# A change to a kernel

A Trainium2 kernel in Tile. Each change is traced through the code before it is run; then its result is given, and at the end why.

## The inputs

From the reference program:

~~~python
D_MODEL = 2048
BATCH = 1
SEQ = 256
DEPTH = 1
CHUNK = 64
HEAD_DIM = 128
D_MIX = D_MODEL
W_A = 6 * HEAD_DIM
W_B = 6 * HEAD_DIM
N_POOL_GROUPS = 4
POOL_WINDOWS = (2, 4, 8, 16)
G_C = HEAD_DIM
W_C = N_POOL_GROUPS * G_C
D_IN_TOT = 3 * W_A + 2 * W_B + W_C
K_SHORT = 3
K_CONFORMER = 31
K_FFN = 3
D_FF = 5632
RMS_EPS = 1e-6
LN_EPS = 1e-5
kernel_name = "hybrid_conv_pool_streaming_trunk"
_drawn_inputs = setup_inputs
def setup_inputs(seed: int = 0) -> dict:
    key = jax.random.key(seed)
    ks = jax.random.split(key, 20)
    f32 = jnp.float32
    nrm = lambda k, shape, scale: jax.random.normal(k, shape, f32) * scale
    gain = lambda k, shape: 1.0 + 0.05 * jax.random.normal(k, shape, f32)
    return {
        "x": jax.random.normal(ks[0], (BATCH, SEQ, D_MODEL), f32),
        "norm_mix_pre": gain(ks[1], (DEPTH, D_MODEL)),
        "norm_mix_post": gain(ks[2], (DEPTH, D_MODEL)),
        "norm_ffn_pre": gain(ks[3], (DEPTH, D_MODEL)),
        "norm_ffn_post": gain(ks[4], (DEPTH, D_MODEL)),
        "w_in": nrm(ks[5], (DEPTH, D_MODEL, D_IN_TOT), D_MODEL ** -0.5),
        "conv_a_w": nrm(ks[6], (DEPTH, K_SHORT, W_A), K_SHORT ** -0.5),
        "conv_b_w": nrm(ks[7], (DEPTH, K_CONFORMER, W_B), K_CONFORMER ** -0.5),
        "conv_b_bias": nrm(ks[8], (DEPTH, W_B), 0.01),
        "ln_b_gain": gain(ks[9], (DEPTH, W_B)),
        "ln_b_bias": nrm(ks[10], (DEPTH, W_B), 0.01),
        "pool_w": nrm(ks[11], (DEPTH, N_POOL_GROUPS, G_C, G_C), G_C ** -0.5),
        "pool_scale": 1.0 + 0.1 * jax.random.normal(ks[12], (DEPTH, W_C), f32),
        "w_out": nrm(ks[13], (DEPTH, D_MIX, D_MODEL), D_MIX ** -0.5),
        "w_up": nrm(ks[14], (DEPTH, D_MODEL, 2 * D_FF), D_MODEL ** -0.5),
        "conv_ffn_w": nrm(ks[15], (DEPTH, K_FFN, 2 * D_FF), K_FFN ** -0.5),
        "conv_ffn_bias": nrm(ks[16], (DEPTH, 2 * D_FF), 0.01),
        "w_down": nrm(ks[17], (DEPTH, D_FF, D_MODEL), D_FF ** -0.5),
    }
def setup_inputs(seed=0):
    import zlib
    import numpy as np
    out = dict(_drawn_inputs(seed))
    spreads = {}
    factors = {'conv_b_bias': 6.861, 'ln_b_gain': 2.693, 'ln_b_bias': 22.232, 'conv_ffn_bias': 6.916}
    for name, (base, spread) in spreads.items():
        noise = np.random.default_rng([zlib.crc32(name.encode()), seed]).standard_normal(out[name].shape)
        drawn = base * np.exp(spread * noise) if base else spread * noise
        out[name] = __import__('jax').numpy.asarray(drawn.astype(out[name].dtype))
    for name, factor in factors.items():
        out[name] = (out[name] * factor).astype(out[name].dtype)
    return out
~~~

## The kernel

This version passes the check below.

~~~python
from contextlib import ExitStack
import concourse.bass as bass
import concourse.tile as tile
from concourse import mybir
from concourse.masks import make_identity
from concourse._compat import with_exitstack
F32 = mybir.dt.float32
F32R = mybir.dt.float32r
BF16 = mybir.dt.bfloat16
AF = mybir.ActivationFunctionType
ALU = mybir.AluOpType
P = 128
T = 256
D = 2048
KD = D // P
N_HEADS = 6
N_POOL = 4
K_B = 31
KF = 44
RMS_EPS = 1e-6
LN_EPS = 1e-5
WINDOWS = (2, 4, 8, 16)
_FIELDS = [
    ("g_mix", KD), ("g_post", KD), ("g_ffn", KD), ("ca", 3 * N_HEADS), ("cb", K_B * N_HEADS),
    ("cbb", N_HEADS), ("lng", N_HEADS), ("lnb", N_HEADS), ("ps", N_POOL), ("cf", 3 * 2 * KF),
    ("cfb", 2 * KF),
]
_AT, _n = {}, 0
for _name, _w in _FIELDS:
    _AT[_name] = _n
    _n += _w
NV = _n
GROUP_IN, GROUP_OUT, GROUP_UP = 4, 8, 8
IN_PAIRS = (
    [("head", i, (18 + i, 24 + i)) for i in range(N_HEADS)]
    + [("pool", g, (30 + g, 31 + g)) for g in range(0, N_POOL, 2)]
    + [
        x
        for i in range(0, N_HEADS, 2)
        for x in (
            ("cv", i, (6 + i, 12 + i)),
            ("cv", i + 1, (7 + i, 13 + i)),
            ("b", i, (i, i + 1)),
        )
    ]
)
IN_ORDER = [m for _, _, pair in IN_PAIRS for m in pair]
OUT_ORDER = [12, 13, 14, 15] + list(range(0, 12))
UP_ORDER = [x for j in range(KF) for x in (j, KF + j)]
NATURAL = list(range(KF))
AHEAD = 4
POOL_TAPS = 8
PACE = {"head": 5, "pool": 4, "cv": 4, "b": 5}
@with_exitstack
def trunk_kernel(ctx: ExitStack, tc, xt, vec, g_row, pool_w, w_in, w_out, w_up, w_down, out):
    nc = tc.nc
    const = ctx.enter_context(tc.tile_pool(name="const", bufs=1))
    units = ctx.enter_context(tc.tile_pool(name="units", bufs=5))
    psum = ctx.enter_context(tc.tile_pool(name="psum", bufs=6, space=bass.MemoryType.PSUM))
    psmall = ctx.enter_context(tc.tile_pool(name="psmall", bufs=2, space=bass.MemoryType.PSUM))
    stat = ctx.enter_context(tc.tile_pool(name="stat", bufs=2))
    stream = (
        [w_in[i] for i in range(68)]
        + [w_out[i] for i in range(32)]
        + [w_up[i] for i in range(176)]
        + [w_down[i] for i in range(88)]
    )
    raws, parts = {}, {}
    pinned, loading = [False], [True]
    def pin(ins, where=pinned):
        if where[0]:
            tc.keep_in_program_order(ins)
    def cut(pieces):
        n = 1024 // pieces
        return [slice(c * n, (c + 1) * n) for c in range(pieces)]
    def load(i, pieces=1):
        raws[i] = units.tile([P, 1024], F32, tag="raw", bufs=4, name=f"raw{i}")
        for s in cut(pieces):
            pin(nc.sync.dma_start(raws[i][:, s], stream[i][:, s]), loading)
    def split_hi(i, pieces=1):
        if i not in raws:
            load(i)
        hi = units.tile([P, 1024], F32R, tag="whi", name=f"whi{i}")
        lo = units.tile([P, 1024], F32R, tag="wlo", name=f"wlo{i}")
        parts[i] = (hi, lo)
        for s in cut(pieces):
            pin(nc.scalar.activation(hi[:, s], raws[i][:, s], AF.Copy))
    def split_lo(i, pieces=1):
        raw = raws.pop(i)
        hi, lo = parts[i]
        for s in cut(pieces):
            pin(nc.vector.tensor_tensor(
                lo[:, s], raw[:, s], hi[:, s].bitcast(F32), ALU.subtract
            ))
    done = [0]
    def ahead(i, fn=None):
        todo = range(done[0], min(i + AHEAD + 1, len(stream)))
        done[0] = max(done[0], todo.stop)
        for j in todo:
            split_hi(j)
            if fn:
                fn()
                fn = None
            split_lo(j)
        if fn:
            fn()
    background, late = [], []
    clock, closed = [0], [False]
    def run_background(n):
        while n > 0 and background and not closed[0]:
            background.pop(0)()
            n -= 1
    def later(n, fn):
        late.append((clock[0] + n, fn))
    def tick():
        clock[0] += 1
        due = [e for e in late if e[0] <= clock[0]]
        for e in due:
            late.remove(e)
            e[1]()
    def finish_background():
        while background or late:
            run_background(len(background))
            if late:
                late.pop(0)[1]()
    xT = const.tile([P, KD, T], F32, name="xT")
    vec_sb = const.tile([P, NV], F32, name="vec_sb")
    n_first = 3 * KD
    def load_x(k, n):
        src = xt[k // 4][:, (k % 4) * T : (k % 4 + n) * T]
        pin(nc.sync.dma_start(xT[:, k : k + n].rearrange("p k t -> p (k t)"), src), loading)
    load_x(0, 1)
    nc.scalar.dma_start(vec_sb[:, :n_first], vec[:, :n_first])
    load(0, 2)
    load_x(1, 1)
    for c in range(1, 4):
        load_x(2 * c, 2)
        load(c)
    idle = const.tile([P, P], BF16, name="idle")
    nc.vector.memset(idle, 0.0)
    table = const.tile([P, 1], F32, name="table")
    nc.scalar.activation(table, idle[:, :1], AF.Copy)
    def keep_busy(n):
        warm = psum.tile([P, 512], F32, tag="mm", name="warm")
        for _ in range(n):
            tc.keep_in_program_order(
                nc.tensor.matmul(
                    warm, idle, idle[:, None, :].to_broadcast([P, 4, P]), start=True, stop=True
                )
            )
    keep_busy(10)
    def v(name, i):
        return vec_sb[:, _AT[name] + i : _AT[name] + i + 1]
    ones = const.tile([P, P], F32, name="ones")
    nc.gpsimd.memset(ones, 1.0)
    ident = const.tile([P, P], F32, name="ident")
    make_identity(nc, ident)
    mhalf = const.tile([P, 2], F32, name="mhalf")
    nc.gpsimd.memset(mhalf, -0.5)
    def rsqrt(ssq, n, count, eps, name):
        m = stat.tile([P, n], F32, tag=f"m{n}", name=f"m_{name}")
        pin(nc.vector.tensor_scalar(m, ssq, 1.0 / count, eps, ALU.mult, ALU.add))
        r = stat.tile([P, n], F32, tag=f"r{n}", name=f"r_{name}")
        nc.gpsimd.tensor_tensor(r, m, mhalf[:, :n], ALU.pow)
        return r
    def squares_by_token(parts_, name):
        ps = psmall.tile([P, 512], F32, tag="small", name=f"ss_{name}")
        cols = [(t, o) for t in parts_ for o in range(0, t.shape[-1], T)]
        for h in range(2):
            for n, (t, o) in enumerate(cols):
                nc.tensor.matmul(
                    ps[:, h : h + 1], t[:, o + h * P : o + (h + 1) * P], ones[:, :1],
                    start=(n == 0), stop=(n == len(cols) - 1),
                )
        return ps[:, :2]
    def token_rsqrt(parts_, count, eps, name):
        return rsqrt(squares_by_token(parts_, name), 2, count, eps, name)
    def over_partitions(r, name):
        ps = psmall.tile([P, 512], F32, tag="small", name=f"bc_{name}")
        for h in range(2):
            nc.tensor.matmul(
                ps[:, h * P : (h + 1) * P], r[:, h : h + 1].to_broadcast([P, P]), ident,
                start=True, stop=True,
            )
        return ps[:, :T]
    def product(ps, w_hi, w_lo, h, first, last):
        terms = ((w_hi, h[:, 0]), (w_hi, h[:, 1]), (w_lo, h[:, 0]))
        for n, (w, x) in enumerate(terms):
            nc.tensor.matmul(
                ps, w, x, start=first and n == 0, stop=last and n == 2, skip_group_check=True
            )
    def bank(name):
        return psum.tile([P, 2, T], F32, tag="mm", name=name)
    def mm_column(u0, ps, ht, opens, order=NATURAL):
        for h in range(2):
            ahead(u0 + h)
            whi, wlo = parts.pop(u0 + h)
            for kk in range(8):
                k = 8 * h + kk
                c = slice(kk * P, (kk + 1) * P)
                product(ps, whi[:, c], wlo[:, c], ht[:, order[k]], opens and k == 0, k == KD - 1)
            tick()
    def mm_pair(u0, name, ht, order=NATURAL, between=None):
        ps = bank(name)
        mm_column(u0, ps[:, 0], ht, True, order)
        if between:
            between()
        mm_column(u0 + 2, ps[:, 1], ht, False, order)
        return ps
    def mm_group(u0, name, ht, n, before, order=NATURAL):
        pss = [bank(f"{name}{m}") for m in range(n // 2)]
        rows = 8 // n
        for u in range(KD // rows):
            for kk in range(rows):
                before(rows * u + kk)
            ahead(u0 + u)
            whi, wlo = parts.pop(u0 + u)
            for kk in range(rows):
                k = rows * u + kk
                for m in range(n):
                    c = slice((kk * n + m) * P, (kk * n + m + 1) * P)
                    product(
                        pss[m // 2][:, m % 2], whi[:, c], wlo[:, c], ht[:, order[k]],
                        k == 0 and m % 2 == 0, k == KD - 1,
                    )
            tick()
        return pss
    def twice(t):
        return t[:, None, :].to_broadcast([P, 2, T])
    with tc.tile_pool(name="mix", bufs=1) as mix, tc.tile_pool(name="mixt", bufs=2) as mixt:
        h1 = const.tile([P, KD, 2, T], F32R, tag="ht", name="h1")
        sum_x = mix.tile([P, 512], F32, tag="sum", name="sum_x")
        def square_sum(src, total, first, name):
            sq = total
            if not first:
                sq = mixt.tile([P, 512], F32, tag="sq", name=name)
            pin(nc.scalar.activation(sq, src, AF.Square))
            if not first:
                nc.gpsimd.tensor_tensor(total, total, sq, ALU.add)
        def two(t, kg):
            return t[:, 2 * kg : 2 * kg + 2].rearrange("p k t -> p (k t)")
        def make_hi(k, ht, gain):
            pin(nc.scalar.activation(ht[:, k, 0], xT[:, k], AF.Copy, scale=v(gain, k)))
        def make_lo(k, ht, gain):
            pin(nc.vector.scalar_tensor_tensor(
                ht[:, k, 1], xT[:, k], v(gain, k), ht[:, k, 0].bitcast(F32),
                ALU.mult, ALU.subtract,
            ))
        def start(k):
            make_hi(k, h1, "g_mix")
            make_lo(k, h1, "g_mix")
            if k == 0:
                split_hi(0, 2)
                split_lo(0, 2)
                done[0] = 1
            kg = k // 2
            if k % 2:
                if 0 < kg < 5:
                    load_x(2 * kg + 6, 2)
                square_sum(two(xT, kg), sum_x, kg == 0, f"sqx{kg}")
        first = mm_group(0, "in", h1, GROUP_IN, start)
        edge = mix.tile([P, N_POOL, 16], F32, name="edge")
        for g, w in enumerate(WINDOWS):
            for t in range(w - 1):
                nc.gpsimd.memset(edge[:, g, t : t + 1], float(w) / (t + 1))
        pin(nc.sync.dma_start(vec_sb[:, n_first:], vec[:, n_first:]), loading)
        pw_sb = mix.tile([P, N_POOL, P], F32, name="pw_sb")
        pin(nc.sync.dma_start(pw_sb, pool_w.rearrange("g c d -> c g d")), loading)
        loading[0] = False
        y_t = mix.tile([P, KD, 2, T], F32R, name="y_t")
        yo = mix.tile([P, KD, T], F32, name="yo")
        glu6 = mix.tile([P, N_HEADS, T], F32, name="glu6")
        acc6 = mix.tile([P, N_HEADS, 2, T], F32, name="acc6")
        accp = mix.tile([P, 2, T], F32, name="accp")
        stats = {}
        def token_scales():
            bc = over_partitions(stats["rx"], "x")
            r_bc = mix.tile([P, T], F32, name="r_bc")
            nc.scalar.activation(r_bc, bc, AF.Copy)
            rr_bc = mix.tile([P, T], F32, name="rr_bc")
            nc.scalar.activation(rr_bc, bc, AF.Square)
            stats["r"], stats["rr"] = r_bc, rr_bc
        def keep(k, y):
            nc.scalar.activation(y_t[:, k, 0], y, AF.Copy)
            nc.vector.tensor_tensor(y_t[:, k, 1], y, y_t[:, k, 0].bitcast(F32), ALU.subtract)
        def tmp(name):
            return mixt.tile([P, T], F32, tag="t", bufs=7, name=name)
        heads = {}
        def head_glu(i, ps):
            vg = mixt.tile([P, 2, T], F32, tag="vg", name=f"vg{i}")
            nc.vector.tensor_tensor(vg, ps, twice(stats["r"]), ALU.mult)
            nc.scalar.activation(vg[:, 1], vg[:, 1], AF.Sigmoid)
            glu = glu6[:, i]
            nc.gpsimd.tensor_tensor(glu, vg[:, 0], vg[:, 1], ALU.mult)
            acc = [acc6[:, i, j] for j in range(2)]
            cb = lambda s: v("cb", (K_B - 1 - s) * N_HEADS + i)
            nc.scalar.activation(acc[0], glu, AF.Identity, scale=cb(0), bias=v("cbb", i))
            nc.scalar.activation(acc[1], glu, AF.Copy, scale=cb(1))
            def tap(s):
                a, o = acc[s % 2], s - s % 2
                nc.vector.scalar_tensor_tensor(
                    a[:, o:], glu[:, : T - o], cb(s), a[:, o:], ALU.mult, ALU.add
                )
            def close():
                nc.gpsimd.tensor_tensor(
                    acc[0][:, 1:], acc[0][:, 1:], acc[1][:, : T - 1], ALU.add
                )
            ap = accp[:, i % 2]
            base = K_B - POOL_TAPS
            def pool_tap(s):
                if s == base:
                    nc.scalar.activation(ap, glu, AF.Copy, scale=cb(s))
                    return
                o = s - base
                p = tmp(f"p{i}_{s}")
                nc.scalar.activation(p[:, : T - o], glu[:, : T - o], AF.Copy, scale=cb(s))
                nc.gpsimd.tensor_tensor(ap[:, o:], ap[:, o:], p[:, : T - o], ALU.add)
            def pool_close():
                nc.gpsimd.tensor_tensor(
                    acc[1][:, base - 1 :], acc[1][:, base - 1 :], ap[:, : T - base + 1], ALU.add
                )
            def both(s):
                tap(s)
                if s - 2 < POOL_TAPS:
                    pool_tap(base + s - 2)
                if s - 2 == POOL_TAPS:
                    pool_close()
            for s in range(2, base):
                background.append(lambda s=s: both(s))
            background.append(close)
            heads[i] = acc
        def layer_norm():
            acc = [heads[i][0] for i in range(N_HEADS)]
            sq = [heads[i][1] for i in range(N_HEADS)]
            tot = [mix.tile([P, T], F32, name=f"lnt{j}") for j in range(2)]
            def mean():
                for i in range(1, N_HEADS):
                    a = acc[0] if i == 1 else tot[0]
                    nc.gpsimd.tensor_tensor(tot[0], a, acc[i], ALU.add)
                closed[0] = True
                later(2, mean_product)
            def mean_product():
                ps = psmall.tile([P, 512], F32, tag="small", name="ln_mean")
                nc.tensor.matmul(ps[:, :T], ones, tot[0], start=True, stop=True)
                mu = mix.tile([P, T], F32, name="mu")
                nc.scalar.activation(mu, ps[:, :T], AF.Copy, scale=1.0 / (N_HEADS * P))
                stats["mu"] = mu
                closed[0] = False
            def centre(i):
                nc.vector.tensor_tensor(acc[i], acc[i], stats["mu"], ALU.subtract)
                nc.scalar.activation(sq[i], acc[i], AF.Square)
                if i:
                    a = sq[0] if i == 1 else tot[1]
                    nc.gpsimd.tensor_tensor(tot[1], a, sq[i], ALU.add)
            def variance():
                closed[0] = True
                later(2, variance_product)
            def variance_product():
                stats["rl"] = token_rsqrt([tot[1]], N_HEADS * P, LN_EPS, "ln")
                later(1, spread)
            def spread():
                stats["ln"] = over_partitions(stats["rl"], "ln")
                closed[0] = False
            def finish(i):
                nc.vector.tensor_tensor(acc[i], acc[i], stats["ln"], ALU.mult)
                nc.scalar.activation(
                    acc[i], acc[i], AF.Silu, scale=v("lng", i), bias=v("lnb", i)
                )
                keep(N_HEADS + i, acc[i])
            background.append(mean)
            for i in range(N_HEADS):
                background.append(lambda i=i: centre(i))
            background.append(variance)
            for i in range(N_HEADS):
                background.append(lambda i=i: finish(i))
        def pool_group(g, u):
            w = WINDOWS[g]
            pad = 16
            up = mixt.tile([P, pad + T], F32, tag="up", name=f"up{g}")
            nc.gpsimd.memset(up[:, :pad], 0.0)
            nc.vector.tensor_tensor(up[:, pad:], u, stats["r"], ALU.mult)
            s, step, at = up, 1, 0
            while step < w:
                n = mixt.tile([P, pad + T], F32, tag="t", bufs=7, name=f"win{g}_{step}")
                at += step
                nc.gpsimd.tensor_tensor(
                    n[:, at:], s[:, at:], s[:, at - step : pad + T - step], ALU.add
                )
                s, step = n, 2 * step
            def close():
                nc.vector.tensor_tensor(
                    s[:, pad : pad + w - 1], s[:, pad : pad + w - 1], edge[:, g, : w - 1],
                    ALU.mult,
                )
                pooled = tmp(f"pooled{g}")
                nc.vector.scalar_tensor_tensor(
                    pooled, s[:, pad:], 1.0 / w, up[:, pad:], ALU.mult, ALU.subtract
                )
                later(2, lambda: product(pooled))
            def product(pooled):
                ps = psmall.tile([P, 512], F32, tag="small", name=f"pool{g}")
                nc.tensor.matmul(ps[:, :T], pw_sb[:, g], pooled, start=True, stop=True)
                k = 2 * N_HEADS + g
                nc.scalar.activation(y_t[:, k, 0], ps[:, :T], AF.Copy, scale=v("ps", g))
                nc.vector.scalar_tensor_tensor(
                    y_t[:, k, 1], ps[:, :T], v("ps", g), y_t[:, k, 0].bitcast(F32),
                    ALU.mult, ALU.subtract,
                )
            later(2, close)
        def short_conv(i, ps):
            ca = lambda k: v("ca", k * N_HEADS + i)
            cv = tmp(f"cv{i}")
            nc.vector.tensor_tensor(cv, ps[:, 0], stats["rr"], ALU.mult)
            nc.vector.tensor_tensor(cv, ps[:, 1], cv, ALU.mult)
            a = tmp(f"sa{i}")
            nc.scalar.activation(a, cv, AF.Copy, scale=ca(2))
            for s in (1, 2):
                nc.vector.scalar_tensor_tensor(
                    a[:, s:], cv[:, : T - s], ca(2 - s), a[:, s:], ALU.mult, ALU.add
                )
            stats[f"a{i}"] = a
        def short_gate(i, ps):
            br = mixt.tile([P, 2, T], F32, tag="vg", name=f"br{i}")
            nc.vector.tensor_tensor(br, ps, twice(stats["r"]), ALU.mult)
            for j in range(2):
                nc.gpsimd.tensor_tensor(br[:, j], br[:, j], stats.pop(f"a{i + j}"), ALU.mult)
                keep(i + j, br[:, j])
        def evacuate(kind, i, ps):
            if kind == "head":
                head_glu(i, ps)
                if i == N_HEADS - 1:
                    layer_norm()
            elif kind == "pool":
                for j in range(2):
                    pool_group(i + j, ps[:, j])
            elif kind == "cv":
                short_conv(i, ps)
            else:
                short_gate(i, ps)
        u0 = 8
        waiting = [(kind, i, ps) for (kind, i, _), ps in zip(IN_PAIRS, first)]
        def scales_a():
            stats["rx"] = token_rsqrt([sum_x], D, RMS_EPS, "x")
        later(1, scales_a)
        later(2, token_scales)
        def between(kind):
            while waiting:
                evacuate(*waiting.pop(0))
            run_background(PACE[kind])
        for kind, i, _ in IN_PAIRS[GROUP_IN // 2 :]:
            ps = mm_pair(u0, f"in_{kind}{i}", h1, between=lambda: between(kind))
            u0 += 4
            waiting.append((kind, i, ps))
            between(kind)
        sum_y = mix.tile([P, 2, T], F32, tag="sum", name="sum_y")
        last_sq = mix.tile([P, T], F32, name="last_sq")
        def out_tiles(m, ps, n=2):
            sq = sum_y
            if m:
                sq = mixt.tile([P, 2, T], F32, tag="sq", name=f"sqy{m}")
            nc.scalar.activation(sq[:, :n], ps[:, :n], AF.Square)
            if m:
                nc.gpsimd.tensor_tensor(sum_y[:, :n], sum_y[:, :n], sq[:, :n], ALU.add)
            for j in range(n):
                nc.scalar.activation(
                    yo[:, m + j], ps[:, j], AF.Copy, scale=v("g_post", m + j)
                )
        def mixing(k):
            if k == 9:
                finish_background()
            else:
                run_background(4)
        pss = mm_group(u0, "o", y_t, GROUP_OUT, mixing, OUT_ORDER)
        u0 += 16
        for n, ps in enumerate(pss):
            out_tiles(2 * n, ps)
        def most_squares():
            m = stat.tile([P, 2], F32, tag="m2y", name="m_y15")
            nc.vector.tensor_scalar(
                m, squares_by_token([sum_y.rearrange("p j t -> p (j t)")], "y15"),
                1.0 / D, RMS_EPS, ALU.mult, ALU.add,
            )
            stats["m_y"] = m
        for m in range(GROUP_OUT, KD - 2, 2):
            out_tiles(m, mm_pair(u0, f"o{m}", y_t, OUT_ORDER))
            u0 += 4
        ps = bank("o14")
        mm_column(u0, ps[:, 0], y_t, True, OUT_ORDER)
        out_tiles(KD - 2, ps, 1)
        later(1, most_squares)
        last = bank("o15")
        mm_column(u0 + 2, last[:, 0], y_t, True, OUT_ORDER)
        u0 += 4
        pinned[0] = True
        pin(nc.scalar.activation(last_sq, last[:, 0], AF.Square))
        m_y = stat.tile([P, 2], F32, tag="m2", name="m_y")
        ps = squares_by_token([last_sq], "y")
        pin(nc.vector.scalar_tensor_tensor(
            m_y, ps, 1.0 / D, stats["m_y"], ALU.mult, ALU.add
        ))
        r = stat.tile([P, 2], F32, tag="r2", name="r_y")
        nc.gpsimd.tensor_tensor(r, m_y, mhalf, ALU.pow)
        keep_busy(5)
        r_y = over_partitions(r, "y")
        keep_busy(8)
        ahead(u0)
        pin(nc.scalar.activation(yo[:, KD - 1], last[:, 0], AF.Copy, scale=v("g_post", KD - 1)))
        h2 = const.tile([P, KD, 2, T], F32R, tag="ht", name="h2")
        sum_2 = const.tile([P, 512], F32, name="sum_2")
        def scale_y(kg, ks=None):
            ks = ks or slice(2 * kg, 2 * kg + 2)
            r = r_y[:, None, :].to_broadcast([P, ks.stop - ks.start, T])
            pin(nc.vector.tensor_tensor(yo[:, ks], yo[:, ks], r, ALU.mult))
        def add_x(kg, ks=None):
            ks = ks or slice(2 * kg, 2 * kg + 2)
            pin(nc.vector.tensor_tensor(xT[:, ks], xT[:, ks], yo[:, ks], ALU.add))
            for k in range(ks.start, ks.stop):
                make_hi(k, h2, "g_ffn")
        def parts_of(kg):
            for k in (2 * kg, 2 * kg + 1):
                make_lo(k, h2, "g_ffn")
        def weave(k):
            ahead(u0 + k, lambda: elementwise(k))
        def elementwise(k):
            kg, odd = divmod(k, 2)
            if k == 0:
                for j in range(2):
                    scale_y(0, slice(j, j + 1))
                    add_x(0, slice(j, j + 1))
                    make_lo(j, h2, "g_ffn")
            if not odd:
                if kg < 7:
                    scale_y(kg + 1)
                    add_x(kg + 1)
            else:
                if kg < 7:
                    parts_of(kg + 1)
                square_sum(two(xT, kg), sum_2, kg == 0, f"sq2{kg}")
        first = mm_group(u0, "up", h2, GROUP_UP, weave)
        u0 += 16
        pinned[0] = False
    with tc.tile_pool(name="ffn", bufs=1) as ffn, tc.tile_pool(name="ffnt", bufs=2) as ffnt:
        g_hi = ffn.tile([P, KF, T], F32R, name="g_hi")
        g_lo = ffn.tile([P, KF, T], F32R, name="g_lo")
        r2_bc = ffn.tile([P, T], F32, name="r2_bc")
        def scales():
            r_2 = token_rsqrt([sum_2], D, RMS_EPS, "x2")
            later(1, lambda: nc.scalar.activation(r2_bc, over_partitions(r_2, "x2"), AF.Copy))
        later(1, scales)
        blocks = {}
        def transpose_blocks(c):
            t = units.tile([P, 4, T], F32, tag="raw", bufs=4, name=f"blocks{c}")
            blocks[c] = t
            tc.keep_in_program_order(nc.vector.transpose(
                t.rearrange("p k t -> p (k t)"),
                xT[:, 4 * c : 4 * c + 4].rearrange("p k t -> p (k t)"),
            ))
        def move_blocks(c, a):
            for b in range(4):
                src = blocks[c].rearrange("p k (h t) -> p (k h) t", h=2)
                dst = xT[:, 4 * c : 4 * c + 4].rearrange("p k (h t) -> p (k h) t", h=2)
                nc.sync.dma_start(
                    dst[32 * b : 32 * b + 32, :, 32 * a : 32 * a + 32],
                    src[32 * a : 32 * a + 32, :, 32 * b : 32 * b + 32],
                )
        def conv3(u, m, name):
            cf = lambda k: v("cf", k * 2 * KF + m)
            a = ffnt.tile([P, T], F32, tag=name, name=f"{name}{m}")
            nc.scalar.activation(a, u, AF.Identity, scale=cf(2), bias=v("cfb", m))
            for s in (1, 2):
                nc.vector.scalar_tensor_tensor(
                    a[:, s:], u[:, : T - s], cf(2 - s), a[:, s:], ALU.mult, ALU.add
                )
            return a
        def gate(j, ps):
            u = ffnt.tile([P, 2, T], F32, tag="u", name=f"u{j}")
            nc.vector.tensor_tensor(u, ps, twice(r2_bc), ALU.mult)
            a = conv3(u[:, 0], j, "cg")
            nc.scalar.activation(a, a, AF.Silu)
            b = conv3(u[:, 1], KF + j, "cv")
            nc.gpsimd.tensor_tensor(a, a, b, ALU.mult)
            nc.scalar.activation(g_hi[:, j], a, AF.Copy)
            nc.vector.tensor_tensor(g_lo[:, j], a, g_hi[:, j].bitcast(F32), ALU.subtract)
        n_first = GROUP_UP // 2
        for j in range(n_first, KF):
            ps = mm_pair(
                u0, f"gv{j}", h2,
                between=(lambda: [gate(i, first[i]) for i in range(n_first)])
                if j == n_first else None,
            )
            u0 += 4
            gate(j, ps)
            if 4 <= j < 28:
                c, at = divmod(j - 4, 6)
                if at == 0:
                    transpose_blocks(c)
                elif at < 5:
                    move_blocks(c, at - 1)
        tail_sb = const.tile([P, 4, D], F32, tag="ht", name="tail_sb")
        yg = [tail_sb[:, h] for h in range(2)]
        g_post, junk = tail_sb[:, 2], tail_sb[:, 3]
        nc.scalar.dma_start(g_post, g_row.to_broadcast([P, D]))
        ssq = [stat.tile([P, 4], F32, name=f"ssq{h}", tag=f"ssq{h}") for h in range(2)]
        def mm_rows(u, kg, pss, halves=(0, 1)):
            ahead(u)
            whi, wlo = parts[u]
            for j in range(2):
                k = 2 * kg + j
                w1, w2 = whi[:, j * 512 : (j + 1) * 512], wlo[:, j * 512 : (j + 1) * 512]
                for h in halves:
                    s = slice(h * P, (h + 1) * P)
                    nc.tensor.matmul(pss[h], g_hi[:, k, s], w1, start=(k == 0), stop=False)
                    nc.tensor.matmul(pss[h], g_hi[:, k, s], w2, start=False, stop=False)
                    nc.tensor.matmul(pss[h], g_lo[:, k, s], w1, start=False, stop=(k == KF - 1))
        def square_block(nb, h, ps):
            c = slice(nb * 512, (nb + 1) * 512)
            nc.scalar.activation(
                junk[:, c], ps, AF.Square, accum_out=ssq[h][:, nb : nb + 1]
            )
        def gain_block(nb, h, ps):
            c = slice(nb * 512, (nb + 1) * 512)
            nc.vector.tensor_tensor(yg[h][:, c], ps, g_post[:, c], ALU.mult)
        n_kg = KF // 2
        tail = 4
        for nb in range(4):
            ps = [psum.tile([P, 512], F32, tag="mm", name=f"d{nb}{h}") for h in range(2)]
            for kg in range(n_kg - (tail if nb == 3 else 0)):
                mm_rows(u0 + nb * n_kg + kg, kg, ps)
            if nb < 3:
                for h in range(2):
                    square_block(nb, h, ps[h])
                    gain_block(nb, h, ps[h])
        mean3 = []
        for h in range(2):
            s = stat.tile([P, 1], F32, tag="s1", name=f"s{h}")
            nc.vector.tensor_reduce(s, ssq[h][:, :3], mybir.AxisListType.X, ALU.add)
            m = stat.tile([P, 1], F32, tag="m3", name=f"mean3{h}")
            nc.vector.tensor_scalar(m, s, 1.0 / D, RMS_EPS, ALU.mult, ALU.add)
            mean3.append(m)
        def x2(h, k, n):
            return xT[:, k : k + n, h * P : (h + 1) * P]
        def by_tile(t):
            return t.rearrange("p (k c) -> p k c", c=P)
        for h in range(2):
            for kg in range(n_kg - tail, n_kg):
                mm_rows(u0 + 3 * n_kg + kg, kg, ps, (h,))
            square_block(3, h, ps[h])
            m = stat.tile([P, 1], F32, tag="m1", name=f"m_f{h}")
            nc.vector.tensor_scalar(
                m, ssq[h][:, 3:4], 1.0 / D, mean3[h], ALU.mult, ALU.add
            )
            r = stat.tile([P, 1], F32, tag="r1", name=f"r_f{h}")
            nc.gpsimd.tensor_tensor(r, m, mhalf[:, :1], ALU.pow)
            gain_block(3, h, ps[h])
            for k, n in ((0, 4), (4, 4), (8, 4), (12, 4)):
                c = slice(k * P, (k + n) * P)
                y = by_tile(yg[h][:, c])
                if k == 8:
                    nc.scalar.activation(y, y, AF.Copy, scale=r)
                    nc.gpsimd.tensor_tensor(y, y, x2(h, k, n), ALU.add)
                else:
                    nc.vector.scalar_tensor_tensor(y, y, r, x2(h, k, n), ALU.mult, ALU.add)
                nc.sync.dma_start(out[h * P : (h + 1) * P, c], yg[h][:, c])
def _lay_out(np, i):
    f = np.ascontiguousarray
    x = i["x"].reshape(T, D)
    xt = f(x.reshape(T, 4, 4, P).transpose(1, 3, 2, 0).reshape(4, P, 4 * T))
    cols = lambda a, n: a.reshape(-1, n, P).transpose(2, 0, 1).reshape(P, -1)
    vec = f(np.concatenate([
        cols(i["norm_mix_pre"][0], KD), cols(i["norm_mix_post"][0], KD),
        cols(i["norm_ffn_pre"][0], KD), cols(i["conv_a_w"][0], N_HEADS),
        cols(i["conv_b_w"][0], N_HEADS), cols(i["conv_b_bias"][0], N_HEADS),
        cols(i["ln_b_gain"][0], N_HEADS), cols(i["ln_b_bias"][0], N_HEADS),
        cols(i["pool_scale"][0], N_POOL), cols(i["conv_ffn_w"][0], 2 * KF),
        cols(i["conv_ffn_bias"][0], 2 * KF),
    ], axis=1))
    def by_columns(w, order, group, rows=None):
        t = w.reshape(KD, P, -1, P)
        if rows is not None:
            t = t[rows]
        n = 8 // group
        head = t[:, :, order[:group]].reshape(KD // n, n, P, group, P).transpose(0, 2, 1, 3, 4)
        tail = t[:, :, order[group:]].reshape(2, 8, P, -1, P).transpose(3, 0, 2, 1, 4)
        return f(np.concatenate([head.reshape(-1, P, 1024), tail.reshape(-1, P, 1024)]))
    w_down = i["w_down"][0].reshape(KF // 2, 2, P, 4, 512).transpose(3, 0, 2, 1, 4)
    return {
        "xt": xt, "vec": vec, "g_row": f(i["norm_ffn_post"]), "pool_w": f(i["pool_w"][0]),
        "w_in": by_columns(i["w_in"][0], IN_ORDER, GROUP_IN),
        "w_out": by_columns(i["w_out"][0], NATURAL[:KD], GROUP_OUT, OUT_ORDER),
        "w_up": by_columns(i["w_up"][0], UP_ORDER, GROUP_UP),
        "w_down": f(w_down.reshape(88, P, 1024)),
    }
def kernel(**inputs):
    import numpy as np
    import concourse.bacc as bacc
    from concourse.bass_utils import run_bass_kernel_spmd as run
    laid = _lay_out(np, {k: np.asarray(a) for k, a in inputs.items()})
    nc = bacc.Bacc("TRN2", target_bir_lowering=False, num_devices=1)
    args, arrays = [], {}
    for name, a in laid.items():
        arrays[f"in_{name}"] = a
        args.append(nc.dram_tensor(f"in_{name}", a.shape, mybir.dt.from_np(a.dtype), kind="ExternalInput").ap())
    args.append(nc.dram_tensor("out_0", (T, D), F32, kind="ExternalOutput").ap())
    with tile.TileContext(nc, schedule_with_timeline_sim=True) as tc:
        trunk_kernel(tc, *args)
    r = run(nc, [arrays], core_ids=[0])
    return np.asarray(r.results[0]["out_0"]).reshape(1, T, D)
~~~

## The check

Each version is built for the chip and then run in the instruction-level simulator with its race detector on. The run must end, and the outputs must be finite and agree with the reference within bounds. A version can fail by a data race, a semaphore race, a deadlock, NaN or inf, wrong values, a read of memory that it has not written, or a refusal by the build. The simulator fills memory that was never written with NaN and refuses most reads of bytes that still belong to an earlier tile. Tile gives a tile its slot at its first write; tiles of one tag take their slots in the order in which the code first writes them, while other ready work may be reordered; a deadlock over slots is found when the kernel is built.

## Change 1, to the kernel above

~~~diff
--- before.py
+++ after.py
@@ -48,6 +48,7 @@
 OUT_ORDER = [12, 13, 14, 15] + list(range(0, 12))
 UP_ORDER = [x for j in range(KF) for x in (j, KF + j)]
 NATURAL = list(range(KF))
+PAD = 8
 AHEAD = 4
 POOL_TAPS = 8
 PACE = {"head": 5, "pool": 4, "cv": 4, "b": 5}
@@ -56,7 +57,7 @@
     nc = tc.nc
     const = ctx.enter_context(tc.tile_pool(name="const", bufs=1))
     units = ctx.enter_context(tc.tile_pool(name="units", bufs=5))
-    psum = ctx.enter_context(tc.tile_pool(name="psum", bufs=6, space=bass.MemoryType.PSUM))
+    psum = ctx.enter_context(tc.tile_pool(name="psum", bufs=3, space=bass.MemoryType.PSUM))
     psmall = ctx.enter_context(tc.tile_pool(name="psmall", bufs=2, space=bass.MemoryType.PSUM))
     stat = ctx.enter_context(tc.tile_pool(name="stat", bufs=2))
     stream = (
@@ -80,8 +81,8 @@
     def split_hi(i, pieces=1):
         if i not in raws:
             load(i)
-        hi = units.tile([P, 1024], F32R, tag="whi", name=f"whi{i}")
-        lo = units.tile([P, 1024], F32R, tag="wlo", name=f"wlo{i}")
+        hi = units.tile([P, 1024 + PAD], F32R, tag="whi", name=f"whi{i}")[:, :1024]
+        lo = units.tile([P, 1024 + PAD], F32R, tag="wlo", name=f"wlo{i}")[:, :1024]
         parts[i] = (hi, lo)
         for s in cut(pieces):
             pin(nc.scalar.activation(hi[:, s], raws[i][:, s], AF.Copy))
@@ -140,8 +141,10 @@
     nc.vector.memset(idle, 0.0)
     table = const.tile([P, 1], F32, name="table")
     nc.scalar.activation(table, idle[:, :1], AF.Copy)
+    def banks(name):
+        return psum.tile([P, 2, 512], F32, tag="mm", name=name)
     def keep_busy(n):
-        warm = psum.tile([P, 512], F32, tag="mm", name="warm")
+        warm = banks("warm")[:, 0]
         for _ in range(n):
             tc.keep_in_program_order(
                 nc.tensor.matmul(
@@ -183,32 +186,45 @@
                 start=True, stop=True,
             )
         return ps[:, :T]
-    def product(ps, w_hi, w_lo, h, first, last):
+    def product(ps, w_hi, w_lo, h, opens, last):
         terms = ((w_hi, h[:, 0]), (w_hi, h[:, 1]), (w_lo, h[:, 0]))
         for n, (w, x) in enumerate(terms):
             nc.tensor.matmul(
-                ps, w, x, start=first and n == 0, stop=last and n == 2, skip_group_check=True
+                ps, w, x, start=opens and n == 0, stop=last and n == 2, skip_group_check=True
             )
-    def bank(name):
-        return psum.tile([P, 2, T], F32, tag="mm", name=name)
-    def mm_column(u0, ps, ht, opens, order=NATURAL):
+    def wide_product(ps, w_hi, w_lo, h, opens, last):
+        def by_lo():
+            nc.tensor.matmul(ps[:, :T], w_lo, h[:, 0], start=False, stop=False)
+        if last:
+            by_lo()
+        nc.tensor.matmul(ps, w_hi, h, start=opens, stop=last)
+        if not last:
+            by_lo()
+    def mm_column(u0, ps, ht, order=NATURAL, wide=False):
         for h in range(2):
             ahead(u0 + h)
             whi, wlo = parts.pop(u0 + h)
             for kk in range(8):
                 k = 8 * h + kk
                 c = slice(kk * P, (kk + 1) * P)
-                product(ps, whi[:, c], wlo[:, c], ht[:, order[k]], opens and k == 0, k == KD - 1)
+                args = (whi[:, c], wlo[:, c], ht[:, order[k]], k == 0, k == KD - 1)
+                if wide:
+                    wide_product(ps, *args)
+                else:
+                    product(ps[:, :T], *args)
             tick()
-    def mm_pair(u0, name, ht, order=NATURAL, between=None):
-        ps = bank(name)
-        mm_column(u0, ps[:, 0], ht, True, order)
+    def mm_pair(u0, name, ht, order=NATURAL, between=None, wide=False):
+        ps = banks(name)
+        mm_column(u0, ps[:, 0], ht, order, wide)
         if between:
             between()
-        mm_column(u0 + 2, ps[:, 1], ht, False, order)
-        return ps
+        mm_column(u0 + 2, ps[:, 1], ht, order, wide)
+        return ps if wide else ps[:, :, :T]
     def mm_group(u0, name, ht, n, before, order=NATURAL):
-        pss = [bank(f"{name}{m}") for m in range(n // 2)]
+        pss = []
+        for m in range(n // 4):
+            ps = banks(f"{name}{m}")
+            pss += [ps[:, j].rearrange("p (j t) -> p j t", j=2) for j in range(2)]
         rows = 8 // n
         for u in range(KD // rows):
             for kk in range(rows):
@@ -225,10 +241,13 @@
                     )
             tick()
         return pss
+    def padded(pool, name, **kw):
+        t = pool.tile([P, KD, 2 * T + PAD], F32R, name=name, **kw)
+        return t[:, :, : 2 * T].rearrange("p k (j t) -> p k j t", j=2)
     def twice(t):
         return t[:, None, :].to_broadcast([P, 2, T])
     with tc.tile_pool(name="mix", bufs=1) as mix, tc.tile_pool(name="mixt", bufs=2) as mixt:
-        h1 = const.tile([P, KD, 2, T], F32R, tag="ht", name="h1")
+        h1 = padded(const, "h1", tag="ht")
         sum_x = mix.tile([P, 512], F32, tag="sum", name="sum_x")
         def square_sum(src, total, first, name):
             sq = total
@@ -267,7 +286,7 @@
         pw_sb = mix.tile([P, N_POOL, P], F32, name="pw_sb")
         pin(nc.sync.dma_start(pw_sb, pool_w.rearrange("g c d -> c g d")), loading)
         loading[0] = False
-        y_t = mix.tile([P, KD, 2, T], F32R, name="y_t")
+        y_t = padded(mix, "y_t")
         yo = mix.tile([P, KD, T], F32, name="yo")
         glu6 = mix.tile([P, N_HEADS, T], F32, name="glu6")
         acc6 = mix.tile([P, N_HEADS, 2, T], F32, name="acc6")
@@ -484,15 +503,15 @@
         for m in range(GROUP_OUT, KD - 2, 2):
             out_tiles(m, mm_pair(u0, f"o{m}", y_t, OUT_ORDER))
             u0 += 4
-        ps = bank("o14")
-        mm_column(u0, ps[:, 0], y_t, True, OUT_ORDER)
-        out_tiles(KD - 2, ps, 1)
+        ps = banks("o14")
+        mm_column(u0, ps[:, 0], y_t, OUT_ORDER)
+        out_tiles(KD - 2, ps[:, :1, :T], 1)
         later(1, most_squares)
-        last = bank("o15")
-        mm_column(u0 + 2, last[:, 0], y_t, True, OUT_ORDER)
+        last = ps[:, 1, :T]
+        mm_column(u0 + 2, ps[:, 1], y_t, OUT_ORDER)
         u0 += 4
         pinned[0] = True
-        pin(nc.scalar.activation(last_sq, last[:, 0], AF.Square))
+        pin(nc.scalar.activation(last_sq, last, AF.Square))
         m_y = stat.tile([P, 2], F32, tag="m2", name="m_y")
         ps = squares_by_token([last_sq], "y")
         pin(nc.vector.scalar_tensor_tensor(
@@ -504,9 +523,9 @@
         r_y = over_partitions(r, "y")
         keep_busy(8)
         ahead(u0)
-        pin(nc.scalar.activation(yo[:, KD - 1], last[:, 0], AF.Copy, scale=v("g_post", KD - 1)))
-        h2 = const.tile([P, KD, 2, T], F32R, tag="ht", name="h2")
-        sum_2 = const.tile([P, 512], F32, name="sum_2")
+        pin(nc.scalar.activation(yo[:, KD - 1], last, AF.Copy, scale=v("g_post", KD - 1)))
+        h2 = padded(const, "h2", tag="ht")
+        sum_2 = const.tile([P, T], F32, name="sum_2")
         def scale_y(kg, ks=None):
             ks = ks or slice(2 * kg, 2 * kg + 2)
             r = r_y[:, None, :].to_broadcast([P, ks.stop - ks.start, T])
@@ -535,7 +554,12 @@
             else:
                 if kg < 7:
                     parts_of(kg + 1)
-                square_sum(two(xT, kg), sum_2, kg == 0, f"sq2{kg}")
+                sq = mixt.tile([P, 2, T], F32, tag="sq", name=f"sq2{kg}")
+                pin(nc.scalar.activation(sq, xT[:, 2 * kg : 2 * kg + 2], AF.Square))
+                for j in range(2):
+                    a = (sq[:, 0], sum_2)[kg > 0]
+                    if kg or j:
+                        nc.gpsimd.tensor_tensor(sum_2, a, sq[:, j], ALU.add)
         first = mm_group(u0, "up", h2, GROUP_UP, weave)
         u0 += 16
         pinned[0] = False
@@ -574,7 +598,12 @@
             return a
         def gate(j, ps):
             u = ffnt.tile([P, 2, T], F32, tag="u", name=f"u{j}")
-            nc.vector.tensor_tensor(u, ps, twice(r2_bc), ALU.mult)
+            if ps.shape[-1] == T:
+                nc.vector.tensor_tensor(u, ps, twice(r2_bc), ALU.mult)
+            else:
+                nc.scalar.activation(u, ps[:, :, T:], AF.Copy)
+                nc.vector.tensor_tensor(u, ps[:, :, :T], u, ALU.add)
+                nc.vector.tensor_tensor(u, u, twice(r2_bc), ALU.mult)
             a = conv3(u[:, 0], j, "cg")
             nc.scalar.activation(a, a, AF.Silu)
             b = conv3(u[:, 1], KF + j, "cv")
@@ -583,13 +612,17 @@
             nc.vector.tensor_tensor(g_lo[:, j], a, g_hi[:, j].bitcast(F32), ALU.subtract)
         n_first = GROUP_UP // 2
         for j in range(n_first, KF):
-            ps = mm_pair(
-                u0, f"gv{j}", h2,
-                between=(lambda: [gate(i, first[i]) for i in range(n_first)])
-                if j == n_first else None,
-            )
+            if j == n_first:
+                for i, n in enumerate((2, 3, 5, 7)):
+                    later(n, lambda i=i: gate(i, first[i]))
+            ps = mm_pair(u0, f"gv{j}", h2, wide=True)
             u0 += 4
-            gate(j, ps)
+            if j == n_first:
+                later(4, lambda ps=ps: gate(n_first, ps))
+            elif j == n_first + 1:
+                later(1, lambda ps=ps: gate(n_first + 1, ps))
+            else:
+                gate(j, ps)
             if 4 <= j < 28:
                 c, at = divmod(j - 4, 6)
                 if at == 0:
@@ -623,7 +656,8 @@
         n_kg = KF // 2
         tail = 4
         for nb in range(4):
-            ps = [psum.tile([P, 512], F32, tag="mm", name=f"d{nb}{h}") for h in range(2)]
+            pair = banks(f"d{nb}")
+            ps = [pair[:, h] for h in range(2)]
             for kg in range(n_kg - (tail if nb == 3 else 0)):
                 mm_rows(u0 + nb * n_kg + kg, kg, ps)
             if nb < 3:
~~~

### Trace

1. The hunks in order.
 - `PAD = 8` is new.
 - The `psum` pool goes from 6 slots to 3.
 - The `whi`/`wlo` tiles grow to 1032 elements and are viewed as 1024.
 - `banks` makes `[P, 2, 512]` tiles of tag `mm`; `warm` takes half of one.
 - `product` renames a parameter. `wide_product` streams 512 columns. `mm_column` and `mm_pair` put each column in its own bank.
 - `mm_group` cuts four outputs from each `banks` tile.
 - `padded` makes h1, h2 and y_t.
 - o14 and o15 share one tile.
 - `sum_2` shrinks to `[P, T]`, with a new square-and-add sequence.
 - `gate` gains a branch for wide sums.
 - The first gates move from `between` to `later(n, ...)`; gates 4 and 5 are also deferred.
 - The w_down sums use one `banks` tile per block.

2. PSUM space. A `[P, 2, 512]` F32 tile has 4096 B per partition, or two banks. Three slots give six banks and `psmall` gives two, for 8 of 8. Each `ps[:, j]` is exactly one bank, so no matmul output crosses a bank. This fits.

3. SBUF, in bytes per partition with small tiles rounded up to 32.
 - const: xT 16384, vec_sb 2528, idle 256, table 32, ones 512, ident 512, mhalf 32, tag `ht` 16*520*4 = 33280, sum_2 1024. Sum 54560.
 - units: 4*4096 + 10*4128 = 57664.
 - stat: nine tags, two slots, at most 32 each: 576.
 - mix: 80640 (y_t is 33280 of it). mixt: 4096 + 7616 + 4096 + 2176 = 17984. Together 98624.
 - ffn: 2*45056 + 1024 = 91136. ffnt: 2048 + 2048 + 4096 = 8192. Together 99328, the larger.
 - The peak is 54560 + 57664 + 576 + 99328 = 212128. The Trainium skill's SBUF page gives about 208 KiB usable, 212992. The old peak was 212128 - 512 - 320 + 1024 = 212320, so the new one is smaller. The shrunken `sum_2` pays for the padding.

4. Do the padded views read pad bytes? `hi[:, s]` stays in columns 0 to 1023. `t[:, :, : 2 * T]` drops the pad before the split into (j, t). `whi[:, c]` ends at 1024. The pad is never named by a read.

5. Is `wide_product` right arithmetically? At k = 0, `start=opens` opens all 512 columns of the bank; w_hi·hi lands in 0:256 and w_hi·lo in 256:512. Then `by_lo` adds w_lo·hi into 0:256. At k = 7 it is the wide product, then `by_lo`. At k = 15 `by_lo` comes first and the wide matmul stops the whole range. The `start` clears has_written on this one bank only, and the other column lives in another bank, which matches the rule on the Trainium skill's PSUM page. The moving operand has 512 columns, at the limit. The wide branch of `gate` copies 256:512 to `u` and adds 0:256, with one PSUM input per VectorE instruction. The sum is complete.

6. Are three `mm` slots enough? In the input loop, `first` holds one slot and the running pair another; evacuation is written before the next pair. In the output, two group tiles and one pair make three, and `out_tiles` of the group is written before o10. Near the end o14, warm and warm are held; up0 and up1 reuse slots whose readers or matmuls come earlier. No cycle shows there. In the w_up phase up0 and up1 hold two and gv4 the third; gv5 needs a slot, and up0's comes free after gates 0 and 1. Gates at 2 and 3 ticks fall inside gv4, which has four ticks, so that slot returns. Their exact place is traced in step 8.

7. `sum_2`: at kg = 0, j = 0 does nothing and j = 1 writes sq0 + sq1. At kg = 1 and kg = 7 both j add in place. The first access is a write. `squares_by_token` now finds one 256-wide part, so the token sum is complete. o14 and o15 occupy bank 0 and bank 1 of one tile; `last = ps[:, 1, :T]` is read after its column.

8. The deferred gates. Who writes `r2_bc` before the first gate reads it? Its only writer is the inner lambda in `scales`: `later(1, lambda: nc.scalar.activation(r2_bc, ...))`. Let the clock be c when `later(1, scales)` runs. No tick lies between it and the first loop trip, so the `(2, 3, 5, 7)` entries are set from c too. The list `late` is then: scales c+1, gate 0 c+2, gate 1 c+3, gate 2 c+5, gate 3 c+7.
 - First tick, after unit 0 of gv4: `clock[0]` becomes c+1. `scales` runs and calls `later(1, ...)`, which appends the r2_bc writer at c+2, behind all four gates.
 - Second tick, after unit 1: the clock is c+2. `due` keeps list order: gate 0, then the r2_bc writer.
 - gate 0 has `ps.shape[-1] == T`, so it issues `nc.vector.tensor_tensor(u, ps, twice(r2_bc), ALU.mult)` with `r2_bc` unwritten.
 
 Could Tile turn the order round? It tracks dependences from the order of the code, so the later write would follow this read, not feed it. The removed `between` ran after both ticks of the first column, when both the c+1 and c+2 entries had finished; that guarantee went with it. Gate 1 at c+3 would be after the write; gate 0 is not.

9. Remaining places. Gate 4 by `later(4)` after gv4 lands at the end of gv5, and gate 5 by `later(1)` inside gv6; gates 2 and 3 at c+5 and c+7 land in gv5, before gv6 needs a slot. gv6 is the third tile after up1, so up1's slot is free by then, or up0's. The w_down tile uses two banks with a start on each at k = 0.

10. Forecast. Space, banks and arithmetic close. The read in step 8 is fixed by the order of a Python list and holds on every schedule: the first `gate` multiplies by a tile that nothing has written yet. `r2_bc` has no slot at that point, so the read should be stopped as one of unwritten memory, whether at the build or in the run, before any output values are compared.

Verdict before the run: it reads memory that it has not written, or goes out of bounds (chance of passing: 4 in 100).

### Result

The version read memory that it had not written, or went out of bounds.

~~~text
RuntimeError: Attempt to read data for sbuf tensor r2_bc_4410 (id: 503) accessed memory that's potentially conflicting with
  - win2_2_1402 (line 403, id: 179)
  - sa3_2150 (line 306, id: 268)
  - sa4_2436 (line 306, id: 298)
  - p5_29_2518 (line 306, 
~~~

## Trying a fix

Step 8 found this fault: gate 0, due at c+2, precedes the writer there. `r2_bc_4410` (id 503) is the tile read; `win2_2_1402` (line 403, id 179) and the others are earlier conflicting tiles. The message is cut after `p5_29_2518`. The first gate must come after c+2.

~~~diff
--- before.py
+++ after.py
@@ -614,5 +614,5 @@
         for j in range(n_first, KF):
             if j == n_first:
-                for i, n in enumerate((2, 3, 5, 7)):
+                for i, n in enumerate((3, 4, 5, 7)):
                     later(n, lambda i=i: gate(i, first[i]))
             ps = mm_pair(u0, f"gv{j}", h2, wide=True)
~~~

The `r2_bc` writer runs at c+2, and every gate now comes at c+3 or later. Gates 0 and 1 still fall on the last two ticks of gv4, so up0's readers are all written before gv5 needs its slot. No tile or byte is added. The remaining risk is a second fault hidden behind this one, such as in the wide sums or the slot order of later pairs, which the trace found sound. Chance of passing: 88 in 100.

The patched version passed the check.

The run confirms that the reordered gates pass the check; the patched version was not run on a chip. It cures the fault, and gates 0 and 1 each come one tick later than in change 1, which gate 1 did not need. "The first gate must come after c+2" is too strong: behind the writer at c+2 would do. "Gates 0 and 1 still fall on the last two ticks" is false of "still": they fell on gv4's second and third.

## Why change 1 failed

The deciding rule is in the check's text: the simulator refuses most reads of bytes that still belong to an earlier tile. A write that the code places after a read of the same bytes can only follow it. Before change 1, `between` ran after both ticks of the first column, with the writer done.

A chip (not run) would be harmed: gate 0 would scale its sums by stale bytes, and those enter `g_hi[:, 0]` and `g_lo[:, 0]`.

The trace in hindsight. The forecast was right. Step 8 decided it: "gate 0, then the r2_bc writer" is the list order at c+2, and its ticks recount correctly.

Step 9 is right that up1's slot is free before gv6, and wrong only in its alternative "or up0's": gv5 takes up0's slot and keeps it until gate 5 at c+9, inside gv6, so up0's is not free; up1's is, after gate 3 at c+7, and so is gv4's, after gate 4 at c+8. The finding does not depend on it. The space total of 212128 B recounts correctly.

Step 10's "no slot at that point" is not settled by the message: it gives `r2_bc` an address that overlaps older tiles, without saying when it was assigned. The patched version retains the three PSUM slots, the padding and `wide_product`, which supports steps 2 to 7 in the simulator only.

To carry over. When work is moved onto a deferred queue with tick counts, list the entries due at the same tick in append order, including those that a callback appends later, and check that each tile's writer comes before its first reader.
